# A change to a kernel

A Trainium2 kernel in raw Bass. Each change is traced through the code before it is run; then its result is given, and at the end why.

## The inputs

From the reference program:

~~~python
D_MODEL = 1024
BATCH = 1
SEQ = 512
DEPTH = 1
DEC_BATCH = 1
DEC_SEQ = 256
PAST_LEN = 128
MLA_HEADS = 8
MLA_NOPE_DIM = 64
MLA_ROPE_DIM = 32
MLA_V_DIM = 64
Q_LORA_RANK = 256
KV_LORA_RANK = 128
ROPE_THETA = 10000.0
DIFF_HEADS = 4
DIFF_HEAD_DIM = 64
MLA_WIDTH = MLA_HEADS * MLA_V_DIM
DIFF_WIDTH = DIFF_HEADS * 2 * DIFF_HEAD_DIM
MIX_WIDTH = MLA_WIDTH + DIFF_WIDTH
IN_SIZES = (Q_LORA_RANK, KV_LORA_RANK, MLA_ROPE_DIM, DIFF_WIDTH, DIFF_WIDTH, DIFF_WIDTH)
IN_WIDTH = Q_LORA_RANK + KV_LORA_RANK + MLA_ROPE_DIM + 3 * DIFF_WIDTH
N_EXPERTS = 16
N_GROUPS = 4
EXPERTS_PER_GROUP = N_EXPERTS // N_GROUPS
TOP_K = 2
D_FF_EXPERT = 512
Q_BLOCK = 128
LN_EPS = 1e-5
RMS_EPS = 1e-6
ALPHA = (2 * DEPTH) ** 0.25
BETA = (8 * DEPTH) ** -0.25
kernel_name = "hybrid_mla_diffattn_grouped_moe_encoder"
_drawn_inputs = setup_inputs
def setup_inputs(seed: int = 0) -> dict:
    key = jax.random.key(seed)
    ks = jax.random.split(key, 26)
    def nrm(k, shape, scale):
        return jax.random.normal(k, shape, jnp.float32) * scale
    return {
        'x_prompt': nrm(ks[0], (BATCH, SEQ, D_MODEL), 1.0),
        'x_sample': nrm(ks[1], (DEC_BATCH, DEC_SEQ, D_MODEL), 1.0),
        'ln0_g': 1.0 + nrm(ks[2], (D_MODEL,), 0.01),
        'ln0_b': nrm(ks[3], (D_MODEL,), 0.01),
        'w_in': nrm(ks[4], (DEPTH, D_MODEL, IN_WIDTH), D_MODEL ** -0.5),
        'g_q': 1.0 + nrm(ks[5], (DEPTH, Q_LORA_RANK), 0.01),
        'g_kv': 1.0 + nrm(ks[6], (DEPTH, KV_LORA_RANK), 0.01),
        'w_uq': nrm(ks[7], (DEPTH, Q_LORA_RANK, MLA_HEADS * (MLA_NOPE_DIM + MLA_ROPE_DIM)), Q_LORA_RANK ** -0.5),
        'w_ukv': nrm(ks[8], (DEPTH, KV_LORA_RANK, MLA_HEADS * (MLA_NOPE_DIM + MLA_V_DIM)), KV_LORA_RANK ** -0.5),
        'lam_q1': nrm(ks[9], (DEPTH, DIFF_HEAD_DIM), 0.1),
        'lam_k1': nrm(ks[10], (DEPTH, DIFF_HEAD_DIM), 0.1),
        'lam_q2': nrm(ks[11], (DEPTH, DIFF_HEAD_DIM), 0.1),
        'lam_k2': nrm(ks[12], (DEPTH, DIFF_HEAD_DIM), 0.1),
        'g_sub': 1.0 + nrm(ks[13], (DEPTH, 2 * DIFF_HEAD_DIM), 0.01),
        'w_o': nrm(ks[14], (DEPTH, MIX_WIDTH, D_MODEL), BETA * MIX_WIDTH ** -0.5),
        'ln1_g': 1.0 + nrm(ks[15], (DEPTH, D_MODEL), 0.01),
        'ln1_b': nrm(ks[16], (DEPTH, D_MODEL), 0.01),
        'w_router': nrm(ks[17], (D_MODEL, N_EXPERTS), D_MODEL ** -0.5),
        'b_router': nrm(ks[18], (N_EXPERTS,), 0.01),
        'w_gate': nrm(ks[19], (DEPTH, N_EXPERTS, D_MODEL, D_FF_EXPERT), D_MODEL ** -0.5),
        'w_up': nrm(ks[20], (DEPTH, N_EXPERTS, D_MODEL, D_FF_EXPERT), D_MODEL ** -0.5),
        'w_down': nrm(ks[21], (DEPTH, N_EXPERTS, D_FF_EXPERT, D_MODEL), BETA * D_FF_EXPERT ** -0.5),
        'ln2_g': 1.0 + nrm(ks[22], (DEPTH, D_MODEL), 0.01),
        'ln2_b': nrm(ks[23], (DEPTH, D_MODEL), 0.01),
    }
def setup_inputs(seed=0):
    import zlib
    import numpy as np
    out = dict(_drawn_inputs(seed))
    spreads = {}
    factors = {'g_q': 8.0,
     'g_kv': 8.0,
     'lam_q1': 3.614,
     'lam_k1': 8.0,
     'g_sub': 19.67,
     'ln1_b': 2.783,
     'ln2_g': 31.836,
     'ln2_b': 32.84,
     'lam_q2': 3.068,
     'lam_k2': 4.484}
    for name, (base, spread) in spreads.items():
        noise = np.random.default_rng([zlib.crc32(name.encode()), seed]).standard_normal(out[name].shape)
        drawn = base * np.exp(spread * noise) if base else spread * noise
        out[name] = __import__('jax').numpy.asarray(drawn.astype(out[name].dtype))
    for name, factor in factors.items():
        out[name] = (out[name] * factor).astype(out[name].dtype)
    return out
~~~

## The kernel

This version passes the check below. Parts that the changes do not touch are left out, as marked.

~~~python
import math
import concourse.bass as bass
from concourse import mybir
F = mybir.dt.float32
FR = mybir.dt.float32r
I32 = mybir.dt.int32
ALU = mybir.AluOpType
ACT = mybir.ActivationFunctionType
AX = mybir.AxisListType.X
P = 128
D = 1024
KD = D // P
# ... lines 13 to 27 left out
FF = 512
# ... lines 29 to 38 left out
def encoder_trunk(nc, x_prompt, x_sample, ln0_g, ln0_b, w_in, g_q, g_kv, w_uq, w_ukv, lam_q1, lam_k1,
                  lam_q2, lam_k2, g_sub, w_o, ln1_g, ln1_b, w_router, b_router, w_gate, w_up, w_down,
# ... lines 41 to 43 left out
    def at(name, kb, shape, dt=F):
        n = 1
        for s in shape[1:]:
            n *= s
        assert base + kb * KB + (2 if dt == mybir.dt.bfloat16 else 4) * n <= nc.sbuf_usable_end, name
        return nc.alloc_sbuf_tensor_at(name, list(shape), dt, offset=base + int(kb * KB))
# ... lines 50 to 63 left out
    ident = small("ident", [P, P])
# ... lines 65 to 71 left out
    psum = [nc.alloc_psum_tensor(f"bank{i}", [P, 512], F) for i in range(8)]
# ... lines 73 to 122 left out
    dqk = [[at(f"{n}{i}", ((78, 81, 84, 87), (96, 99, 114, 117))[i][j], [P, TOK], FR)
            for j, n in enumerate(("dq_h", "dq_l", "dk_h", "dk_l"))] for i in range(2)]
    dvv = [[at(f"{n}{i}", ((90, 93), (120, 123))[i][j], [P, NT, P], FR) for j, n in enumerate(("dv_h", "dv_l"))] for i in range(2)]
# ... lines 126 to 200 left out
    def wait(eng, semaphore, value):
        if not isinstance(value, int) or value > 0:
            eng.wait_ge(semaphore, value)
            if eng is nc.gpsimd and not isinstance(value, int):
                eng.sem_inc(s_passed, 1)
# ... lines 206 to 238 left out
        if h == 3:
            bank_order[4] += [("V", 1, tp) for tp in range(3)]
        if h in BLOCK_OF:
            bank_order[4].append(("B", BLOCK_OF[h], 0))
        if h + 2 < HEADS:
            bank_order[5] += [("K", h + 2, 0), ("K", h + 2, 1), ("Q", h + 2, 0), ("Q", h + 2, 1)]
        if h in BLOCK_OF:
            bank_order[5].append(("B", BLOCK_OF[h], 1))
    bank_of = {g: b for b in FILL_BANKS for g in bank_order[b]}
    nth = {g: i for b in FILL_BANKS for i, g in enumerate(bank_order[b])}
    nth_high = {g: i for b in FILL_BANKS for i, g in enumerate([g for g in bank_order[b] if g[0] != "Q"])}
    nth_q = {("Q", h, x): 2 * h + x for h in range(HEADS) for x in range(2)}
    def wait_filled(eng, g):
        eng.wait_ge(s_f[bank_of[g]], nth[g] + 1)
    def wait_high(eng, g):
        eng.wait_ge(s_fh[bank_of[g]], nth_high[g] + 1)
    def wait_released(eng, g):
        eng.wait_ge(s_fr[bank_of[g]], nth[g] + 1)
    def filled(g):
        bank = psum[bank_of[g]]
        if g[0] == "v":
            return bank[:], dv_st[g[1] % 2][0][:], dv_st[g[1] % 2][1][:]
        if g[0] == "V":
            vs = slice(2 * g[2], 2 * g[2] + 2)
            return bank[:].rearrange("p (t n) -> p t n", t=2), v_h[g[1]][:, vs, :], v_l[g[1]][:, vs, :]
        t0, n, _ = SEQS[g[2]]
        if g[0] == "B":
            return bank[:, 0:n], st_h[:, t0:t0 + n], st_l[:, t0:t0 + n]
        i = g[1] % 2
        r = slice(NOPE * i, NOPE * i + NOPE)
        return bank[r, 0:n], k_h[i][r, t0:t0 + n], k_l[i][r, t0:t0 + n]
    MT = HEADS * NT
    DT = DH * NT
    Z0 = MT + 1
    def mtile(g):
        h, i = g // NT, g % NT
        x = int(i >= NT_P)
        return h, x, SEQS[x][1], SEQS[x][2], i - NT_P * x
    def dtile(g):
        h, i = g // NT, g % NT
        x = int(i >= NT_P)
        return h, x, SEQS[x][1], SEQS[x][2], i - NT_P * x
    def unit_last(w):
        return (w // 2) * NT + (NT_P if w % 2 == 0 else NT) - 1
    def mla_free(h, x):
        return NT * (h - 2) + (NT_P if x == 0 else NT)
    B_PIECES = {2: (0, 0, 0, 7), 3: (0, 0, 7, 15), 5: (0, 0, 15, 17), 0: (-1, 0, 17, 24)}
    B_LATE = {0: (-1, 1, 0, 8), 1: (-1, 1, 8, 24)}
    KQ_SLOTS = {2: ("K", 0), 3: ("K", 1), 4: ("Q", 0), 5: ("Q", 1)}
    O_EARLY, O_LATE, O_ADDS_FIRST, O_ADDS_LAST = {}, {}, {}, {}
    for k in range(0, 4, 2):
        z = 3 + 3 * (k // 2)
        O_EARLY[z], O_LATE[z], O_ADDS_FIRST[z + 1] = ((k, 0, 6),), ((k, 6, 12),), k
        O_LATE[z + 1], O_EARLY[z + 2], O_ADDS_LAST[z + 2] = ((k + 1, 0, 6),), ((k + 1, 6, 12),), k + 1
    WO_SLOTS = {15: 0, 16: 1, 17: 2, 21: 3}
    for k in range(4, 12):
        z = 9 + 2 * (k - 4)
        O_EARLY[z], O_LATE[z], O_EARLY[z + 1], O_ADDS_LAST[z + 1] = ((k, 0, 4),), ((k, 4, 8),), ((k, 8, 12),), k
    W_BANKS = (7, 4)
    ln1g_sb = at("ln1g_sb", 30, [P, D])
    ln1b_sb = at("ln1b_sb", 34, [P, D])
    ax = [at(f"ax{i}", (38, 198)[i], [P, D]) for i in range(2)]
    x1T = at("x1T", 202, [P, KD, P])
    raw = {X: [at(f"raw{X}{i}", 78 + 16 * n + 4 * i, [P, 2 * FF]) for i in range(4)] for n, X in enumerate("GUD")}
    raw_g2 = [at(f"rawG2{i}", (70, 194, 198, 202)[i], [P, 2 * FF]) for i in range(4)]
    def raw_of(X, t, i):
        return raw_g2[i] if X == "G" and isinstance(t, int) and t == 2 else raw[X][i]
    wh_ = {X: [at(f"e{X}h{i}", kb + 4 * i, [P, 2 * FF], FR) for i in range(4)] for X, kb in (("U", 6), ("D", 38), ("G", 126))}
    wl_ = {X: [at(f"e{X}l{i}", kb + 4 * i, [P, 2 * FF], FR) for i in range(4)] for X, kb in (("U", 22), ("D", 54))}
    wl_["G"] = [at(f"eGl{i}", (142, 146, 182, 186)[i], [P, 2 * FF], FR) for i in range(4)]
    x1_rows = nc.dram_tensor("x1_rows", (TOK + P, D), F).ap()
    acc_rows = nc.dram_tensor("acc_rows", (TOK + P, D), F).ap()
    cursor = [150 * KB]
    def tmp(name, shape, dt=F):
        n = 4
        for v in shape[1:]:
            n *= v
        off = cursor[0]
        cursor[0] += (n + 31) // 32 * 32
        assert cursor[0] <= 162 * KB, name
        return nc.alloc_sbuf_tensor_at(name, list(shape), dt, offset=base + off)
    BF = mybir.dt.bfloat16
    wr_sb = tmp("wr_sb", [P, KD, NE])
    br_sb = tmp("br_sb", [P, NE])
    before = tmp("before", [P, P], BF)
    ones = tmp("ones", [P, P], BF)
    i128 = tmp("i128", [P, P], BF)
    i32a = tmp("i32a", [P, P], I32)
    itile = tmp("itile", [P, MAX_TILES])
    iexp = tmp("iexp", [P, NE])
    iexp_up = tmp("iexp_up", [P, NE])
    unit = tmp("unit", [P, NE])
    prow = tmp("prow", [P, 1])
    padrow = tmp("padrow", [P, 1])
    tile_base = tmp("tile_base", [P, 2, NT])
    sg = tmp("sg", [P, NT, NE])
    bs = tmp("bs", [P, NT, NE])
    beat = tmp("beat", [P, NT * NG, EPG, EPG])
    rank = tmp("rank", [P, NT, NE])
    top2 = tmp("top2", [P, NT, NE])
    gscore = tmp("gscore", [P, NT, NG])
    gbeat = tmp("gbeat", [P, NT, NG, NG])
    grank = tmp("grank", [P, NT * NG])
    gsel = tmp("gsel", [P, NT * NG])
    picks = tmp("picks", [P, 2, NT, NE])
    prod = tmp("prod", [P, 2, NT, NE])
    prod2 = tmp("prod2", [P, 2, NT, NE])
    member = tmp("member", [P, NT + 1, NE], BF)
    more = tmp("more", [P, NE])
    upto = tmp("upto", [P, NE])
    cnt_i = tmp("cnt_i", [P, NE], I32)
    first_more = tmp("first_more", [P, NE])
    r1 = tmp("r1", [P, NT])
    gate = tmp("gate", [P, 2, NT])
    place = tmp("place", [P, 2, NT])
    place_i = tmp("place_i", [P, 2, NT], I32)
    blk = tmp("blk", [P, 2, NT])
    low = tmp("low", [P, 2, NT])
    row_less_low = tmp("row_less_low", [P, 2, NT])
    exp_of = tmp("exp_of", [P, 2, NT])
    tile_of = tmp("tile_of", [P, 2, NT])
    idx_f = tmp("idx_f", [P, MAX_TILES])
    le = tmp("le", [1, MAX_MORE + 1, NE])
    te_f = tmp("te_f", [1, MAX_TILES])
    hot = at("hot", 162, [P, 2 * NT, P], BF)
    in_tile = at("in_tile", 165, [P, 2 * NT, MAX_TILES])
    vals = at("vals", 167, [P, 2 * NT, 2, MAX_TILES], BF)
    gate_part = at("gate_part", 172, [P, 3, 2 * NT], BF)
    gate_rest = at("gate_rest", 173, [P, 2, 2 * NT])
    gate_vals = at("gate_vals", 174, [P, 2 * NT, 3, MAX_TILES], BF)
    idx_tab = small("idx_tab", [P, MAX_TILES], I32)
    gate_tab = small("gate_tab", [P, MAX_TILES])
    tile_expert = small("tile_expert", [1, MAX_TILES], I32)
    n_more_sb = small("n_more_sb", [1, 1], I32)
    s_ln1w, s_rt = sem("ln1_weights_landed"), sem("router_weights_landed")
    s_x1 = sem("x1_ready")
    s_x1t, s_x1e, s_log = sem("x1_transposed"), sem("x1T_ready"), sem("logits")
    s_ax, s_x1st, s_stored = sem("scaled_x1"), sem("x1_stored"), [sem(f"scaled_x1_stored{i}") for i in range(2)]
    s_zrow, s_zst = sem("zero_rows"), sem("zero_rows_stored")
    s_consts = sem("router_constants")
    s_rexp, s_member, s_prefix = sem("router_exp"), sem("router_members"), sem("router_prefix")
    s_hot, s_vals, s_slots = sem("one_hots"), sem("one_hot_values"), sem("slot_table")
    s_gvals, s_gslots = sem("one_hot_gates"), sem("slot_gates")
# ... lines 382 to 392 stand in the diff
    idx_g = small("idx_g", [P, 1], I32)
    s_idxtab, s_idxg, s_gather = sem("index_table_ready"), sem("gather_index"), sem("rows_gathered")
    def gather_rows():
        nc.gpsimd.indirect_dma_start(out=xg[:], out_offset=None, in_=x1_rows,
                                     in_offset=bass.IndirectOffsetOnAxis(ap=idx_g[:, 0:1], axis=0),
                                     bounds_check=TOK + P - 1, oob_is_err=False).then_inc(s_gather, 16)
    def diff_banks(g):
        return ((0, 1), (7, 4))[g % 2]
    turned_probs = psum[5]
    def out_bank(g):
        return psum[(6, 2)[g % 2]][:, 0:P]
    def mix_parts(n, c):
        return ((mixM_h, mixM_l), (mixD_h, mixD_l))[n][0][:, c, :], ((mixM_h, mixM_l), (mixD_h, mixD_l))[n][1][:, c, :]
    def front_sync(sp):
        def load_x(t):
            src = x_prompt[0, t * P:(t + 1) * P, :] if t < NT_P else x_sample[0, (t - NT_P) * P:(t - NT_P + 1) * P, :]
            sp.dma_start(res[:, t, :], src).then_inc(s_x[t], 16)
        def load_block(b):
            if b >= 2:
                wait_filled(sp, ("B", b - 2, 1))
            sp.dma_start(wb_raw[b % 2][:].rearrange("p (c n) -> p c n", c=KD), w_in_v[:, :, block_cols(b)]).then_inc(s_wb[b % 2], 16)
        def load_q_weights(p):
            if p >= 2:
                wait_filled(sp, ("Q", 2 * p - 3, 1))
            else:
                sp.wait_ge(s_c, NT)
            sp.dma_start(mq_raw[p % 2][:], w_uq_v[:, :, 2 * p:2 * p + 2, :]).then_inc(s_mq[p % 2], 16)
        def store_x(t):
            sp.wait_ge(s_xln, t + 1)
            sp.dma_start(xln_rows[t * P:(t + 1) * P, :], res[:, t, :]).then_inc(s_xst, 16)
        def store_v(t):
            wait_released(sp, ("v", t))
            for j in range(2):
                sp.dma_start(dv_rows[j][t * P:(t + 1) * P, :], f32(dv_st[t % 2][j][:])).then_inc(s_vst[t % 2], 16)
        def store_block(b):
            wait_released(sp, ("B", b, 0))
            wait_released(sp, ("B", b, 1))
            for j, t in enumerate((st_h, st_l)):
                sp.dma_start(dqk_rows[j][b], f32(t[:])).then_inc(s_bst, 16)
        def load_diff(h):
            for j in range(4):
                sp.dma_start(f32(dqk[h % 2][j][:]), dqk_rows[j % 2][2 * h + j // 2]).then_inc(s_dop[h % 2], 16)
            for j in range(2):
                sp.dma_start(f32(dvv[h % 2][j][:]), dv_rows[j][:, h * P:(h + 1) * P].rearrange("(t p) n -> p t n", p=P)
                             ).then_inc(s_dop[h % 2], 16)
        def load_wo(n):
            for c in range(4):
                sp.dma_start(wo_raw[n][c][:], w_o[0, (4 * n + c) * P:(4 * n + c + 1) * P, :]).then_inc(s_wo[n], 16)
        load_x(0)
        sp.dma_start(ln_g[:], bcast(ln0_g, D)).then_inc(s_lng, 16)
        sp.dma_start(ln_b[:], bcast(ln0_b, D)).then_inc(s_lnb, 16)
        for i in range(2):
            cs = slice(4 * i, 4 * i + 4)
            sp.dma_start(wc_raw[:, cs, :], w_in_v[:, cs, 0:CW]).then_inc(s_wc[i], 16)
            if i == 0:
                load_x(1)
        for i in range(2):
            cs = slice(4 * i, 4 * i + 4)
            sp.dma_start(wv_raw[:, cs, :], w_in_v[:, cs, CW + 2 * DW:CW + 3 * DW]).then_inc(s_wv[i], 16)
            load_x(2 + i)
# ... lines 453 to 460 left out
        for i, v in enumerate((lam_q1, lam_k1, lam_q2, lam_k2)):
# ... lines 462 to 514 left out
    def front_pe(pe):
        def transpose_x(t):
            pe.wait_ge(s_xln, t + 1)
            for hf in range(2):
                q = 2 * t + hf
                wait(pe, s_tl, q - 1)
                for j in range(4):
                    c = 4 * hf + j
                    last = nc.tensor.transpose(psum[q % 2][:, j * P:(j + 1) * P], res[:, t, c * P:(c + 1) * P], ident[:])
# ... lines 524 to 529 left out
        def highs_first(pairs):
            return [p for i, p in enumerate(pairs) if i % 3 < 2] + pairs[2::3]
# ... lines 532 to 576 left out
        def turn_c(p):
# ... lines 578 to 584 left out
            for i in range(nt):
                t = t0 // P + i
                src = craw[:, t, j * P:(j + 1) * P] if j < 3 else krd[:, t, :, :].rearrange("p a n -> p (a n)")
                last = nc.tensor.transpose(psum[6 + p % 2][:, i * P:(i + 1) * P], src, ident[:])
# ... lines 589 to 639 left out
        def turn_probs(g):
# ... lines 641 to 644 left out
            for j in range(mtile(g)[3]):
                js = slice(j * P, (j + 1) * P)
                t = nc.tensor.transpose(psum[2 + g % 2][:, js], me[g % NME][:, js], ident[:])
            t.then_inc(m_pt, 1)
        def product(w, js):
# ... lines 650 to 657 left out
            pairs = three([(v_h[h // 4][:, t, vs], v_l[h // 4][:, t, vs], pT_h[x][:, j, :], pT_l[x][:, j, :])
                           for j, t in enumerate(range(SEQS[x][0] // P, SEQS[x][0] // P + nk))])
# ... lines 660 to 703 left out
        def diff_turn_probs(g):
# ... lines 705 to 708 left out
            for j in range(dtile(g)[3]):
                js = slice(j * P, (j + 1) * P)
                t = nc.tensor.transpose(turned_probs[:, js], pp[g % 2][:, js], ident[:])
# ... lines 712 to 723 left out
        def diff_turn_output(g):
            pe.wait_ge(s_osb, g + 1)
            nc.tensor.transpose(out_bank(g), o_sb[g % 2][:], ident[:]).then_inc(s_ot, 1)
# ... lines 727 to 1053 left out
    def front_pool(pool):
# ... lines 1055 to 1065 left out
        def low(out, raw, hi):
            return nc.gpsimd.tensor_tensor(out, raw, f32(hi), ALU.subtract)
# ... lines 1068 to 1112 left out
        nc.gpsimd.memset(ident[:], 0.0).then_inc(s_ident, 1)
        nc.gpsimd.memset(minus_half[:], -0.5).then_inc(s_ident, 1)
        pool.wait_ge(s_ident, 2)
        nc.gpsimd.affine_select(out=ident[:], in_=ident[:], compare_op=ALU.not_equal, fill=1.0, base=0,
# ... lines 1117 to 1153 left out
    def front_dve(dve):
# ... lines 1155 to 1178 left out
        def c_variance(t):
            dve.wait_ge(s_cq, 2 * t + 2)
            for i, n in enumerate((QR, KVR)):
# ... lines 1182 to 1368 left out
                ln_shift(t + 1)
            c_variance(t - 1)
            if t != 4:
                low(("v", (0, 1, None, 2)[t - 2]))
            if t == 2:
                dve.wait_ge(s_const, CONSTS)
                lv = lam_in[:].rearrange("p (a b) n -> p a b n", b=2)
                then(nc.vector.tensor_tensor(lam_prod[:], lv[:, :, 0, :], lv[:, :, 1, :], ALU.mult))
                nc.vector.reduce_sum(lam_s[:], lam_prod[:], axis=AX).then_inc(s_lam, 1)
            if t == 4:
                dve.wait_ge(s_lam, 2)
                then(nc.vector.tensor_tensor(lam_col[:], lam_e[:, 0:1], lam_e[:, 1:2], ALU.subtract))
                nc.vector.tensor_scalar_add(lam_col[:], lam_col[:], LAM_INIT).then_inc(s_lam, 1)
                dve.wait_ge(s_const, CONSTS)
                nc.vector.tensor_scalar_mul(gsub_col[:], gsub_col[:], 1.0 - LAM_INIT)
            if t == NT - 1:
                rotate(0)
        c_normed(4)
        c_variance(5)
        c_normed(5)
        rotate(1)
        low(("v", 3))
        c_low(0)
        c_low(1)
        c_low(2)
        c_low(3)
        low(("v", 4))
        low(("v", 5))
        for p in range(4, 8):
            c_low(p)
        low(("B", 0, 0))
        low(("B", 0, 1))
        low(("K", 0, 0))
        low(("K", 0, 1))
        q_rotated(0, 0)
        q_rotated(0, 1)
        low(("V", 0, 0))
        low(("V", 0, 1))
        low(("K", 1, 0))
        maximum(0)
        low(("K", 1, 1))
        low(("V", 0, 2))
        q_rotated(1, 0)
        maximum(1)
        reciprocal(0)
        low(("B", 1, 0))
        maximum(2)
        reciprocal(1)
        q_rotated(1, 1)
        for s in range(MT + 3):
            if s == 1:
                low(("B", 1, 1))
            mla_slot(s)
            if s >= Z0 - 4:
                diff_slot(s - Z0)
        for z in range(MT + 3 - Z0, DT + 4):
            diff_slot(z)
    with nc.Block() as block:
        @block.sync
        def _(sp):
# ... lines 1429 to 1435 stand in the diff
            sp.wait_ge(s_pv, DT)
# ... lines 1437 to 1451 stand in the diff
                sp.dma_start(acc_rows[t * P:(t + 1) * P, :], ax[t % 2][:]).then_inc(s_stored[t % 2], 16)
            sp.wait_ge(s_zst, 32)
            for i in range(2):
                sp.wait_ge(s_stored[i], 16 * (NT // 2))
# ... lines 1456 to 1467 stand in the diff
            def turn_x1(t):
                pe.wait_ge(s_x1, t + 1)
                pe.wait_ge(s_bias, 2 * DT)
                wait(pe, s_x1e, 2 * t)
                for hf in range(2):
                    for j in range(4):
                        c = 4 * hf + j
                        last = nc.tensor.transpose(psum[hf][:, j * P:(j + 1) * P], res[:, t, c * P:(c + 1) * P], ident[:])
                    last.then_inc(s_x1t, 1)
            def logits(t):
                pe.wait_ge(s_x1e, 2 * t + 2)
                pe.wait_ge(s_rt, 32)
                pe.wait_ge(s_y, 12)
                for c in range(KD):
                    last = nc.tensor.matmul(psum[2][:, t * NE:(t + 1) * NE], x1T[:, c, :], wr_sb[:, c, :],
                                            start=(c == 0), stop=(c == KD - 1))
                last.then_inc(s_log, 1)
            for k in range(16, 18):
                front_o_part(k, 0, 12)
            turn_x1(0)
            for t in range(3, NT):
                front_o_part(12 + 2 * t, 0, 12)
                front_o_part(13 + 2 * t, 0, 12)
                logits(t - 3)
                turn_x1(t - 2)
            logits(NT - 3)
            turn_x1(NT - 2)
            logits(NT - 2)
            turn_x1(NT - 1)
            logits(NT - 1)
            pe.wait_ge(s_member, 1)
            pe.wait_ge(s_consts, 1)
            pe.wait_ge(s_y, 24)
            m = member[:].rearrange("p t e -> p (t e)")
            nc.tensor.matmul(psum[3][:, 0:(NT + 1) * NE], before[:], m, start=True, stop=False)
            for d in range(1, NT + 1):
                last = nc.tensor.matmul(psum[3][:, d * NE:(NT + 1) * NE], ones[:], m[:, 0:(NT + 1 - d) * NE], start=False,
                                        stop=(d == NT))
            last.then_inc(s_prefix, 1)
            pe.wait_ge(s_vals, 1)
            for n in range(2 * NT):
                pe.wait_ge(s_hot, n + 1)
                last = nc.tensor.matmul(psum[5][:, 0:2 * MAX_TILES], hot[:, n, :], vals[:, n].rearrange("p a b -> p (a b)"),
                                        start=(n == 0), stop=(n == 2 * NT - 1))
            last.then_inc(s_slots, 1)
            pe.wait_ge(s_gvals, 1)
            for n in range(2 * NT):
                last = nc.tensor.matmul(psum[7][:, 0:3 * MAX_TILES], hot[:, n, :],
                                        gate_vals[:, n].rearrange("p a b -> p (a b)"), start=(n == 0), stop=(n == 2 * NT - 1))
            last.then_inc(s_gslots, 1)
        @block.scalar
        def _(act):
# ... lines 1520 to 1526 stand in the diff
                if t == NT - 1:
                    act.wait_ge(s_o, 24)
                    high0("G", range(3))
                act.wait_ge(s_x1, t + 1)
                if t >= 2:
                    act.wait_ge(s_stored[t % 2], 16 * (t // 2))
                for hf in range(2):
                    act.wait_ge(s_x1t, 2 * t + hf + 1)
                    wait(act, s_log, t)
                    nc.scalar.activation(x1T[:, 4 * hf:4 * hf + 4, :], psum[hf][:].rearrange("p (c n) -> p c n", c=4),
                                         ACT.Copy).then_inc(s_x1e, 1)
                if t == NT - 1:
                    high0("G", range(3, 4))
                nc.scalar.activation(ax[t % 2][:], res[:, t, :], ACT.Copy, scale=ALPHA).then_inc(s_ax, 1)
            act.wait_ge(s_log, NT)
            nc.scalar.activation(sg[:], psum[2][:, 0:NT * NE].rearrange("p (t e) -> p t e", t=NT), ACT.Exp,
                                 scale=-1.0).then_inc(s_rexp, 1)
            act.wait_ge(s_x1st, 16 * NT)
            act.wait_ge(s_ax, NT)
            act.wait_ge(s_x1t, 2 * NT)
            high0("U", range(4))
            act.wait_ge(s_stored[0], 16 * (NT // 2))
            high0("D", range(4))
        @block.gpsimd
        def _(pool):
            n = [0]
            def done(ins):
                n[0] += 1
                ins.then_inc(s_pool2, 1)
                pool.wait_ge(s_pool2, n[0])
            s_pool2 = sem("router_pool_step")
            front_pool(pool)
            pool.wait_ge(s_pv, DT)
            nc.gpsimd.memset(ax[1][:], 0.0).then_inc(s_zrow, 1)
            done(nc.gpsimd.memset(before[:], 1.0))
            nc.gpsimd.memset(ones[:], 1.0)
            nc.gpsimd.memset(unit[:], 1.0)
            nc.gpsimd.memset(beat[:], 0.0)
            nc.gpsimd.memset(gbeat[:], 0.0)
            nc.gpsimd.memset(member[:], 0.0)
            done(nc.gpsimd.affine_select(out=before[:], in_=before[:], compare_op=ALU.is_gt, fill=0.0, base=0,
                                         pattern=[[1, P]], channel_multiplier=-1))
            def counted(dst, pattern, base0, mult):
                w = 1
                for _, k in pattern:
                    w *= k
                done(nc.gpsimd.iota(i32a[:, 0:w], pattern=pattern, base=base0, channel_multiplier=mult))
                done(nc.gpsimd.tensor_copy(dst, i32a[:, 0:w]))
            counted(i128[:], [[1, P]], 0, 0)
            counted(itile[:], [[1, MAX_TILES]], 0, 0)
            counted(iexp[:], [[1, NE]], 0, 0)
            counted(iexp_up[:], [[1, NE]], 1 - NE, 0)
            counted(prow[:], [[1, 1]], 0, 1)
            counted(padrow[:], [[1, 1]], TOK, 1)
            counted(tile_base[:].rearrange("p a t -> p (a t)"), [[0, 2], [P, NT]], -TOK, 0)
            nc.gpsimd.memset(te_f[:], 0.0).then_inc(s_consts, 1)
            for t in range(NT):
                pool.wait_ge(s_var, NT + t + 1)
                nc.gpsimd.tensor_tensor(rstd[:, t:t + 1], mv[:, t, 1:2], minus_half[:, 0:1], ALU.pow).then_inc(s_rstd, 1)
# ... lines 1586 to 1592 left out
        def _(dve):
# ... lines 1594 to 1612 left out
            for i in range(4):
                dve.wait_ge(s_hi["G"], i + 1)
                nc.vector.tensor_tensor(wl_["G"][i][:], raw["G"][i][:], f32(wh_["G"][i][:]), ALU.subtract).then_inc(s_lo["G"], 1)
# ... lines 1616 to 1713 left out
            then(tt(prod[:].rearrange("p a t e -> p a (t e)"), picks[:].rearrange("p a t e -> p a (t e)"), scores, ALU.mult))
            dve.wait_ge(s_slots, 1)
            then(ts(idx_f[:], psum[5][:, 0:MAX_TILES], padrow[:], None, ALU.add))
            tt(idx_tab[:], idx_f[:], psum[5][:, MAX_TILES:2 * MAX_TILES], ALU.add).then_inc(s_idxtab, 1)
            a = step(tt(le[:], upto[0:1, :].unsqueeze(1).to_broadcast([1, MAX_MORE + 1, NE]),
                        itile[0:1, 0:MAX_MORE + 1].unsqueeze(2).to_broadcast([1, MAX_MORE + 1, NE]), ALU.is_le))
            b = step(reduce(flat(gate), both(prod), axis=AX, op=ALU.add))
            dve.wait_ge(s_dve, a)
            reduce(te_f[:, NE:MAX_TILES], le[:], axis=AX, op=ALU.add)
            a = step(nc.vector.tensor_copy(te_f[:, 0:NE], iexp[0:1, :]))
            dve.wait_ge(s_dve, b)
            b = step(tt(r1[:], gate[:, 0, :], gate[:, 1, :], ALU.add))
            dve.wait_ge(s_dve, a)
            a = step(nc.vector.tensor_scalar_min(te_f[:], te_f[:], NE - 1.0))
            dve.wait_ge(s_dve, b)
            b = step(nc.vector.reciprocal(r1[:], r1[:]))
            dve.wait_ge(s_dve, a)
            nc.vector.tensor_copy(tile_expert[:], te_f[:])
            nc.vector.tensor_copy(n_more_sb[:], upto[0:1, NE - 1:NE])
            dve.wait_ge(s_dve, b)
            then(tt(gate[:], gate[:], r1[:].unsqueeze(1).to_broadcast([P, 2, NT]), ALU.mult))
            then(nc.vector.tensor_copy(gate_part[:, 0, :], flat(gate)))
            then(tt(gate_rest[:, 0, :], flat(gate), gate_part[:, 0, :], ALU.subtract))
            then(nc.vector.tensor_copy(gate_part[:, 1, :], gate_rest[:, 0, :]))
            then(tt(gate_rest[:, 1, :], gate_rest[:, 0, :], gate_part[:, 1, :], ALU.subtract))
            then(nc.vector.tensor_copy(gate_part[:, 2, :], gate_rest[:, 1, :]))
            for j in range(3):
                last = tt(gate_vals[:, :, j, :], in_tile[:], gate_part[:, j, :].unsqueeze(2).to_broadcast(full), ALU.mult)
            last.then_inc(s_gvals, 1)
    s_ln2w = sem("ln2_weights_landed")
    ln2g_sb = at("ln2g_sb", 150, [P, D])
    ln2b_sb = at("ln2b_sb", 154, [P, D])
    gsil = at("gsil", 170, [P, FF])
    hid = at("hid", 172, [P, FF])
    hT_h = at("hT_h", 174, [P, FF], FR)
    hT_l = at("hT_l", 176, [P, FF], FR)
    yg = at("yg", 178, [P, D])
    xgT_h = at("xgT_h", 162, [P, KD, P], FR)
    xgT_l = at("xgT_l", 166, [P, KD, P], FR)
    idx_s = small("idx_s", [P, 1], I32)
    gate_col = small("gate_col", [P, 1])
    s_used = {X: sem(f"e{X}_used") for X in "GUD"}
    used0 = {"G": 0, "U": 0, "D": 4}
    s_idxs, s_gcol, s_scatter = sem("scatter_index"), sem("gate_column"), sem("rows_added")
    s_tx, s_xh, s_xl = sem("xg_transposed"), sem("xgT_high"), sem("xgT_low")
    s_silu, s_hid = sem("silu"), sem("hidden")
    s_ht, s_hh, s_hl = sem("hidden_transposed"), sem("hT_high"), sem("hT_low")
    s_yg, s_gtab = sem("expert_rows"), sem("gate_table_ready")
    s_acc = s_x
    def first_iteration(t):
        return isinstance(t, int) and t == 1
    def iterate(eng, iteration):
        count = eng.value_load(n_more_sb[0:1, 0:1], min_val=0, max_val=MAX_MORE) + NE
        iteration(1, False)
        with eng.Fori(2, count - 1) as t:
            iteration(t, False)
        iteration(count - 1, True)
        return count
    with nc.Block() as block:
        @block.sync
# ... lines 1774 to 1791 stand in the diff
                load("U", t + 1)
                load("G", t + 2)
                load("D", t + 1)
            load("U", count - 1)
            load("D", count - 1)
            sp.dma_start(ln2g_sb[:], bcast(ln2_g[0], D)).then_inc(s_ln2w, 16)
            sp.dma_start(ln2b_sb[:], bcast(ln2_b[0], D)).then_inc(s_ln2w, 16)
            sp.wait_ge(s_scatter, 16 * count)
            for t in range(NT):
                sp.dma_start(res[:, t, :], acc_rows[t * P:(t + 1) * P, :]).then_inc(s_acc[t], 16)
# ... lines 1802 to 1808 stand in the diff
                for hf in range(2):
                    for j in range(4):
                        c = 4 * hf + j
                        last = nc.tensor.transpose(psum[4 + hf][:, j * P:(j + 1) * P], xg_chunk(c), ident[:])
                    last.then_inc(s_tx, 1)
            def inner(X, t, units):
                out = psum["GU".index(X)][:]
                for i in units:
                    if i == 0:
                        wait(pe, s_silu if X == "G" else s_hid, t)
                    wait(pe, s_xl, 2 * t + 1 + i // 2)
                    wait(pe, s_lo[X], 4 * t + i + 1)
                    for j in range(2):
                        c, cs = 2 * i + j, slice(j * FF, (j + 1) * FF)
                        nc.tensor.matmul(out, xgT_h[:, c, :], wh_[X][i][:, cs], start=(c == 0), stop=False)
# ... lines 1824 to 1834 stand in the diff
                wait(pe, s_yg, t)
                for c in range(4):
                    wait(pe, s_lo["D"], 4 * t + c + 1)
                    cs = slice(c * P, (c + 1) * P)
                    for n in range(2):
                        out, ns = psum[2 + n][:], slice(n * FF, (n + 1) * FF)
                        nc.tensor.matmul(out, hT_h[:, cs], wh_["D"][c][:, ns], start=(c == 0), stop=False)
                        nc.tensor.matmul(out, hT_l[:, cs], wh_["D"][c][:, ns], start=False, stop=False)
                        last = nc.tensor.matmul(out, hT_h[:, cs], wl_["D"][c][:, ns], start=False, stop=(c == 3))
                    last.then_inc(s_used["D"], 1)
            def iteration(t, last):
                inner("G", t, (0, 1))
                turn_h(t - 1)
                inner("G", t, (2, 3))
                down(t - 1)
                if not last:
                    turn_x(t + 1)
                inner("U", t, range(4))
            pe.sem_inc(s_used["D"], used0["D"])
            turn_x(0)
            inner("G", 0, range(4))
            turn_x(1)
            inner("U", 0, range(4))
            count = iterate(pe, iteration)
            turn_h(count - 1)
            down(count - 1)
        @block.scalar
# ... lines 1862 to 1868 stand in the diff
                wait(act, s_tx, 2 * t + hf + 1)
                wait(act, s_used["U"], 4 * t - 2 + 2 * hf)
                nc.scalar.activation(xgT_h[:, 4 * hf:4 * hf + 4, :], psum[4 + hf][:].rearrange("p (c n) -> p c n", c=4),
                                     ACT.Copy).then_inc(s_xh, 1)
            def silu(t):
                wait(act, s_used["G"], 4 * t + 4)
                wait(act, s_hid, t)
                nc.scalar.activation(gsil[:], psum[0][:], ACT.Silu).then_inc(s_silu, 1)
            def h_high(t):
                wait(act, s_ht, t + 1)
                wait(act, s_used["D"], used0["D"] + 4 * t)
                nc.scalar.activation(hT_h[:], psum[6][:], ACT.Copy).then_inc(s_hh, 1)
            def rows(t):
                wait(act, s_used["D"], used0["D"] + 4 * t + 4)
                wait(act, s_gcol, t + 1)
                wait(act, s_scatter, 16 * t)
                nc.scalar.activation(yg[:, 0:FF], psum[2][:], ACT.Copy, scale=gate_col[:])
                nc.scalar.activation(yg[:, FF:D], psum[3][:], ACT.Copy, scale=gate_col[:]).then_inc(s_yg, 1)
            def iteration(t, last):
                x_high(t, 1)
                if not first_iteration(t):
                    high("D", t - 1, (2, 3))
                h_high(t - 1)
                high("U", t)
                silu(t)
                if not last:
                    high("G", t + 1)
                rows(t - 1)
                high("D", t, (0, 1))
                if not last:
                    x_high(t + 1, 0)
            x_high(0, 0)
            x_high(0, 1)
            silu(0)
            high("G", 1)
            x_high(1, 0)
            count = iterate(act, iteration)
            high("D", count - 1, (2, 3))
            h_high(count - 1)
            rows(count - 1)
        @block.vector
        def _(dve):
            def low_part(X, t, units=range(4)):
                for i in units:
                    wait(dve, s_hi[X], 4 * t + i + 1)
                    nc.vector.tensor_tensor(wl_[X][i][:], raw_of(X, t, i)[:], f32(wh_[X][i][:]), ALU.subtract).then_inc(s_lo[X], 1)
            def x_low(t, hf):
                wait(dve, s_xh, 2 * t + hf + 1)
                hs = slice(4 * hf, 4 * hf + 4)
                nc.vector.tensor_tensor(xgT_l[:, hs, :], psum[4 + hf][:].rearrange("p (c n) -> p c n", c=4),
                                        f32(xgT_h[:, hs, :]), ALU.subtract).then_inc(s_xl, 1)
            def hidden(t):
                wait(dve, s_silu, t + 1)
                wait(dve, s_used["U"], 4 * t + 4)
                wait(dve, s_ht, t)
                nc.vector.tensor_tensor(hid[:], gsil[:], psum[1][:], ALU.mult).then_inc(s_hid, 1)
            def h_low(t):
                wait(dve, s_hh, t + 1)
                nc.vector.tensor_tensor(hT_l[:], psum[6][:], f32(hT_h[:]), ALU.subtract).then_inc(s_hl, 1)
            def iteration(t, last):
# ... lines 1929 to 1938 left out
                if not last:
                    low_part("G", t + 1)
# ... lines 1941 to 1949 left out
            low_part("G", 1)
# ... lines 1951 to 1960 left out
        def _(pool):
            def gather(t):
                wait(pool, s_gather, 16 * t)
                nc.gpsimd.tensor_copy(idx_g[:], idx_tab[:, bass.ds(t, 1)]).then_inc(s_idxg, 1)
# ... lines 1965 to 1967 left out
            def add_rows(t):
                wait(pool, s_yg, t)
                nc.gpsimd.tensor_copy(gate_col[:], gate_tab[:, bass.ds(t, 1)]).then_inc(s_gcol, 1)
                wait(pool, s_scatter, 16 * t)
                nc.gpsimd.tensor_copy(idx_s[:], idx_tab[:, bass.ds(t, 1)]).then_inc(s_idxs, 1)
                wait(pool, s_idxs, t + 1)
                wait(pool, s_yg, t + 1)
                pool.indirect_dma_start(out=acc_rows, out_offset=bass.IndirectOffsetOnAxis(ap=idx_s[:, 0:1], axis=0),
# ... lines 1976 to 2065 left out
_INS = ["x_prompt", "x_sample", "ln0_g", "ln0_b", "w_in", "g_q", "g_kv", "w_uq", "w_ukv", "lam_q1", "lam_k1",
        "lam_q2", "lam_k2", "g_sub", "w_o", "ln1_g", "ln1_b", "w_router", "b_router", "w_gate", "w_up",
        "w_down", "ln2_g", "ln2_b"]
# ... lines 2069 to 2083 left out
~~~

## The check

Each version is built for the chip and then run in the instruction-level simulator with its race detector on. The run must end, and the outputs must be finite and agree with the reference within bounds. A version can fail by a data race, a semaphore race, a deadlock, NaN or inf, wrong values, a read of memory that it has not written, or a refusal by the build. The simulator fills memory that was never written with NaN and refuses most reads of bytes that still belong to an earlier tile.

## Change 1, to the kernel above

~~~diff
--- before.py
+++ after.py
@@ -382,11 +382,16 @@
     s_hi = {X: sem(f"e{X}_high") for X in "GUD"}
     s_lo = {X: sem(f"e{X}_low") for X in "GUD"}
     s_raw = {X: [sem(f"raw{X}{i}_landed") for i in range(4)] for X in "GUD"}
-    def unit_src(X, e, i):
+    raw_pair = {X: [at(f"pair{X}{h}", 78 + 16 * n + 8 * h, [P, 4 * FF]) for h in range(2)] for n, X in enumerate("GUD") if n}
+    def pair_src(X, e, h):
         if X == "D":
-            return w_down[0, bass.ds(e, 1), i * P:(i + 1) * P, :].rearrange("a p n -> p (a n)")
-        w = w_gate if X == "G" else w_up
-        return w[0, bass.ds(e, 1), 2 * i * P:(2 * i + 2) * P, :].rearrange("a (p c) n -> p (a c n)", c=2)
+            return w_down[0, bass.ds(e, 1), 2 * h * P:(2 * h + 2) * P, :].rearrange("a (p c) n -> p (a c n)", c=2)
+        return w_up[0, bass.ds(e, 1), 4 * h * P:(4 * h + 4) * P, :].rearrange("a (p c) n -> p (a c n)", c=4)
+    def gate_src(e, i):
+        rows = w_gate[0, bass.ds(e, 1), 4 * (i // 2) * P:(4 * (i // 2) + 4) * P, :].rearrange("a (p c) n -> p a c n", c=4)
+        return rows[:, :, 2 * (i % 2):2 * (i % 2) + 2, :].rearrange("p a c n -> p (a c n)")
+    def landed(X, i):
+        return s_raw[X][i if X == "G" else i // 2]
     def unit_dst(X, i, t=0):
         return raw_of(X, t, i)[:]
     xg = at("xg", 190, [P, D])
@@ -1429,7 +1434,7 @@
             front_sync(sp)
             sp.wait_ge(s_pv, 3 * NT)
             for i in range(3):
-                sp.dma_start(unit_dst("G", i), unit_src("G", 0, i)).then_inc(s_raw["G"][i], 16)
+                sp.dma_start(unit_dst("G", i), gate_src(0, i)).then_inc(s_raw["G"][i], 16)
             sp.wait_ge(s_o, 12)
             sp.dma_start(ln1g_sb[:], bcast(ln1_g[0], D)).then_inc(s_ln1w, 16)
             sp.dma_start(ln1b_sb[:], bcast(ln1_b[0], D)).then_inc(s_ln1w, 16)
@@ -1437,15 +1442,15 @@
             sp.dma_start(wr_sb[:], w_router.rearrange("(c p) n -> p c n", p=P)).then_inc(s_rt, 16)
             sp.dma_start(br_sb[:], bcast(b_router, NE)).then_inc(s_rt, 16)
             for X in "UD":
-                for i in range(4):
-                    sp.dma_start(unit_dst(X, i), unit_src(X, 0, i)).then_inc(s_raw[X][i], 16)
+                for h in range(2):
+                    sp.dma_start(raw_pair[X][h][:], pair_src(X, 0, h)).then_inc(s_raw[X][h], 16)
             sp.wait_ge(s_zrow, 1)
             sp.dma_start(x1_rows[TOK:TOK + P, :], ax[1][:]).then_inc(s_zst, 16)
             sp.dma_start(acc_rows[TOK:TOK + P, :], ax[1][:]).then_inc(s_zst, 16)
             for t in range(NT):
                 if t == NT - 1:
                     sp.wait_ge(s_o, 24)
-                    sp.dma_start(unit_dst("G", 3), unit_src("G", 0, 3)).then_inc(s_raw["G"][3], 16)
+                    sp.dma_start(unit_dst("G", 3), gate_src(0, 3)).then_inc(s_raw["G"][3], 16)
                 sp.wait_ge(s_x1, t + 1)
                 sp.dma_start(x1_rows[t * P:(t + 1) * P, :], res[:, t, :]).then_inc(s_x1st, 16)
                 sp.wait_ge(s_ax, t + 1)
@@ -1456,12 +1461,12 @@
             sp.wait_ge(s_x1st, 16 * NT)
             for i in range(4):
                 sp.wait_ge(s_lo["G"], i + 1)
-                sp.dma_start(unit_dst("G", i), unit_src("G", 1, i)).then_inc(s_raw["G"][i], 16)
+                sp.dma_start(unit_dst("G", i), gate_src(1, i)).then_inc(s_raw["G"][i], 16)
             sp.wait_ge(s_o, 24)
             sp.wait_ge(s_log, NT)
             for i in range(4):
                 sp.wait_ge(s_raw["G"][i], 32)
-                sp.dma_start(unit_dst("G", i, 2), unit_src("G", 2, i)).then_inc(s_raw["G"][i], 16)
+                sp.dma_start(unit_dst("G", i, 2), gate_src(2, i)).then_inc(s_raw["G"][i], 16)
         @block.tensor
         def _(pe):
             front_o_part = front_pe(pe)
@@ -1520,7 +1525,7 @@
             front_act(act)
             def high0(X, units):
                 for i in units:
-                    act.wait_ge(s_raw[X][i], 16)
+                    act.wait_ge(landed(X, i), 16)
                     nc.scalar.activation(wh_[X][i][:], raw[X][i][:], ACT.Copy).then_inc(s_hi[X], 1)
             act.wait_ge(s_zst, 32)
             for t in range(NT):
@@ -1774,18 +1779,21 @@
         def _(sp):
             def load(X, t):
                 e = sp.value_load(tile_expert[0:1, bass.ds(t, 1)], min_val=0, max_val=NE - 1)
-                for i in range(4):
+                for i in range(4) if X == "G" else (1, 3):
                     sp.wait_ge(s_lo[X], 4 * t + i - 3)
-                    sp.dma_start(unit_dst(X, i), unit_src(X, e, i)).then_inc(s_raw[X][i], 16)
+                    if X == "G":
+                        sp.dma_start(unit_dst(X, i), gate_src(e, i)).then_inc(s_raw[X][i], 16)
+                    else:
+                        sp.dma_start(raw_pair[X][i // 2][:], pair_src(X, e, i // 2)).then_inc(s_raw[X][i // 2], 16)
             for X in "UD":
-                for i in range(4):
-                    sp.wait_ge(s_lo[X], i + 1)
-                    sp.dma_start(unit_dst(X, i), unit_src(X, 1, i)).then_inc(s_raw[X][i], 16)
+                for h in range(2):
+                    sp.wait_ge(s_lo[X], 2 * h + 2)
+                    sp.dma_start(raw_pair[X][h][:], pair_src(X, 1, h)).then_inc(s_raw[X][h], 16)
             load("U", 2)
             for i in range(4):
                 sp.wait_ge(s_raw["G"][i], 48)
                 sp.wait_ge(s_lo["G"], 4 + i + 1)
-                sp.dma_start(unit_dst("G", i), unit_src("G", 3, i)).then_inc(s_raw["G"][i], 16)
+                sp.dma_start(unit_dst("G", i), gate_src(3, i)).then_inc(s_raw["G"][i], 16)
             load("D", 2)
             count = sp.value_load(n_more_sb[0:1, 0:1], min_val=0, max_val=MAX_MORE) + NE
             with sp.Fori(2, count - 2) as t:
@@ -1802,7 +1810,7 @@
         @block.tensor
         def _(pe):
             def xg_chunk(c):
-                return xg[:].rearrange("p (i m j) -> p i j m", i=4, j=2)[:, c // 2, c % 2, :]
+                return xg[:].rearrange("p (h m k) -> p h k m", h=2, k=4)[:, c // 4, c % 4, :]
             def turn_x(t):
                 wait(pe, s_gather, 16 * t + 16)
                 wait(pe, s_xl, 2 * t)
@@ -1824,11 +1832,13 @@
                         nc.tensor.matmul(out, xgT_l[:, c, :], wh_[X][i][:, cs], start=False, stop=False)
                         last = nc.tensor.matmul(out, xgT_h[:, c, :], wl_[X][i][:, cs], start=False, stop=(c == KD - 1))
                     last.then_inc(s_used[X], 1)
+            def hid_chunk(c):
+                return hid[:].rearrange("p (h m k) -> p h k m", h=2, k=2)[:, c // 2, c % 2, :]
             def turn_h(t):
                 wait(pe, s_hid, t + 1)
                 wait(pe, s_hl, t)
                 for j in range(4):
-                    last = nc.tensor.transpose(psum[6][:, j * P:(j + 1) * P], hid[:, j * P:(j + 1) * P], ident[:])
+                    last = nc.tensor.transpose(psum[6][:, j * P:(j + 1) * P], hid_chunk(j), ident[:])
                 last.then_inc(s_ht, 1)
             def down(t):
                 wait(pe, s_hl, t + 1)
@@ -1862,7 +1872,7 @@
         def _(act):
             def high(X, t, units=range(4)):
                 for i in units:
-                    wait(act, s_raw[X][i], 16 * t + 16)
+                    wait(act, landed(X, i), 16 * t + 16)
                     wait(act, s_used[X], used0[X] + 4 * t + i - 3)
                     nc.scalar.activation(wh_[X][i][:], raw_of(X, t, i)[:], ACT.Copy).then_inc(s_hi[X], 1)
             def x_high(t, hf):
~~~

### Trace

1. Hunks in order.
 - Hunk 1: `unit_src` is replaced by `raw_pair` (U, D), `pair_src`, `gate_src` and `landed`.
 - Hunks 2 to 4: first-block SP loads use them. G stays at four units on `s_raw["G"][0..3]`; U and D become two DMAs on `s_raw[X][0..1]`.
 - Hunk 5: `high0` waits on `landed(X, i)`.
 - Hunk 6: second-block `load`, the tile-1 loads of U and D, and the tile-3 load of G.
 - Hunks 7 and 8: `xg_chunk` gets stride 4; `hid_chunk` feeds `turn_h` at stride 2, into PSUM bank 6.
 - Hunk 9: `high` waits on `landed(X, i)`.

2. Addresses. For U, n=1, so `raw_pair["U"][h]` starts at 94 + 8h KiB. Each holds 4·512 floats, 8192 bytes, covering 94–102 and 102–110. `raw["U"][i]` starts at 94 + 4i, so pair 0 is exactly units 0 and 1, and pair 1 is units 2 and 3. For D, n=2: pairs at 110 and 118, units at 110, 114, 118, 122. G is filtered out by `if n`. No byte is newly covered. ACT and DVE read `raw[X][i]`, written under the pair's name at the same addresses. Column j of unit i is column 1024·(i%2)+j of its pair.

3. Which rows sit in U? Pair h takes rows 512h to 512h+511 with `(p c)`, c=4, so partition p holds rows 512h+4p+k, k=0..3, each 512 columns. Unit i holds k = 2(i%2) and 2(i%2)+1. `inner` uses c = 2i+j with column slice j·FF, so matmul chunk c has h = c//4 and k = c%4. Check c=5: i=2, j=1, h=1, k=1, rows 512+4p+1.

4. Does xg agree? `"p (h m k) -> p h k m", h=2, k=4` gives index 512h+4m+k; c=5 reads 512+4m+1. That equals the U row on partition m. First (c=0: 4m) and last (c=7: 512+4m+3) agree as well. `turn_x` puts c = 4hf+j into bank 4+hf, and `x_high` copies it to `xgT_h[:, 4*hf:4*hf+4]`, so chunk numbering is kept.

5. Is G in the same order, given that it stays split by four? `gate_src(e, i)` takes rows 512(i//2)+4p+c, then c from 2(i%2) to 2(i%2)+1. For i=3: rows 512+4p+2 and +3, chunks 6 and 7. The result is `[128, 1024]`, matching `unit_dst`. All printed G loads (tiles 0, 1, 2, 3, and `load`) call `gate_src`, so no G tile keeps the old order.

6. Is the gate view legal? The merge `p a c n -> p (a c n)` has a of size 1, and c stride 512 meets n length 512, so it merges to one run of 1024 floats per partition, with partition stride 2048. The dynamic index e enters through `bass.ds(e, 1)` before the slice; the slice adds a constant. The SBUF side is plain `[P, 1024]`, and partitions come from dim 0. Nothing here runs past the weight: the last row is 512+508+3 = 1023.

7. D. `pair_src("D", e, h)` holds rows 256h+2p+c with 1024 columns each. Unit i = 2h+c lands in the c-th 4 KiB, so `wh_["D"][c]` has rows 256(c//2)+2p+c%2. `hid_chunk(c)` reads hid index 256(c//2)+2m+c%2. For c=3 both give 256+2p+1. `turn_h` writes chunk j at `j * P` and `down` reads `hT_h[:, c*P:(c+1)*P]` with `wh_["D"][c]`. Hidden columns come from `inner` in natural order, since W's columns are not permuted. The contraction agrees.

8. Semaphore values for U and D. Tile 0: +16 on `s_raw[X][0]` and `[1]`; `high0` waits 16. Tile 1 raises each to 32; `high("U", 1)` waits 32 on index i//2. Tile t gives 16t+16, one increment per tile and pair. Could two DMAs on one semaphore be in flight and fill each other's count? The Trainium skill's DMA page warns of exactly that. The tile t+1 DMA is issued after `s_lo` covers tile t; `low_part` waits on `s_hi`, and `high` waits on the full count of tile t. The earlier DMA has therefore landed.

9. WAR on the pair. In `load`, i=1 waits `s_lo[X] >= 4t-2`, and i=3 waits 4t. For U, t=2: 6 and 8. Tile 1's units 0 and 1 bring the count to 5 and 6, so 6 means both are read by DVE; DVE's subtraction waits for ACT's high of that unit, so ACT's read is ordered too. For tile 1: waits 2 and 4, covering units 0,1 and 2,3 of tile 0. The last trip, t = count-1, has the same form. DVE's U and D calls are partly among left-out lines, but the count meaning is that of the unchanged G and `high` formulas.

10. Does the later wait for pair 0 close a cycle? Previously unit 0's reload needed only unit 0's low; now it needs unit 1's. For D, ACT issues `high("D", t, (0, 1))` together, and units 2,3 in the next trip. Pair 0 of tile t+1 needs low units 0,1 of tile t, whose data came in one DMA already landed. Pair 1 needs 4(t+1), the same final wait as the former loop. SP still passes U, G, D in that order, so what follows each `load` is gated by the same last value. At tile 2: U waits 8, then G tile 3, then D waits 8; tile 1's D units 2,3 go high in ACT's trip 2, which needs U tile 2 and G tile 3, both issued before that D wait. No cycle is formed.

11. First-block reuse. The U and D pair loads sit where the unit loads sat, after the unchanged `sp.wait_ge(s_pv, DT)`. The pairs cover the same bytes as the units, so earlier tenants such as `dqk` at 96–102 and 114–120 and `dvv` at 120–126 get no weaker ordering. `s_raw["U"][2]`, `[3]` and D's are simply never raised; no printed line waits on them, since both `high` and `high0` use `landed`.

12. Transposes of strided fp32: free-dim steps of 4 and 2 elements on SBUF reads, 128 elements each, staying inside `xg` (max 1023) and `hid` (max 511). Partition step is unchanged and the output is still 128 columns in one bank. The waits `s_gather`, `s_hid`, `s_hl` are untouched, and the whole of `hid` is ordered by `s_hid`.

13. Weighing. No fault was found in ordering, counts, addresses or contraction order. The riskiest new access is the pair-0 reload over two units; `sp.wait_ge(s_lo[X], 4 * t + i - 3)` with i=1 closes it. The remaining doubt is the slice of a dynamically indexed view in `gate_src`. A pass is expected.

Verdict before the run: it passes the check (chance of passing: 88 in 100).

### Result

The version read memory that it had not written, or went out of bounds.

~~~text
RuntimeError: Attempt to read data for sbuf tensor rawU0_203 (id: 160) accessed memory that's potentially conflicting with
  - pairU0_291 (line 49, 
~~~

## Trying a fix

The message, cut after its first conflict, refuses a read made under rawU0_203 because its bytes may conflict with pairU0_291, placed through line 49 in `at`. Change 1 fills U through `raw_pair["U"][0]`, at 94 to 102 KiB, but `high0` still reads `raw[X][i][:]`. For U, unit 0 that is another tensor, at 94 to 98 KiB. The DMA write makes the pair the owner of the bytes, and matching addresses do not pass that ownership to rawU0. The new `raw_pair` line set this off. A repair must make every reader name the tensor that the DMA wrote. `high0`, `high` and `low_part`, the last two through `raw_of`, share the slip for U and D. Rebinding `raw["U"]` and `raw["D"]` to column slices of the pairs mends all of them, and likely any left-out reader.

~~~diff
--- before.py
+++ after.py
@@ -384,4 +384,6 @@
     s_raw = {X: [sem(f"raw{X}{i}_landed") for i in range(4)] for X in "GUD"}
     raw_pair = {X: [at(f"pair{X}{h}", 78 + 16 * n + 8 * h, [P, 4 * FF]) for h in range(2)] for n, X in enumerate("GUD") if n}
+    for X in "UD":
+        raw[X] = [raw_pair[X][i // 2][:, 2 * FF * (i % 2):2 * FF * (i % 2) + 2 * FF] for i in range(4)]
     def pair_src(X, e, h):
         if X == "D":
~~~

Units 2h and 2h+1 become columns 0 to 1023 and 1024 to 2047 of pair h, so readers and the DMA name one tensor, with bytes and counts unchanged. The old U and D tensors are never written or read. The entries are now views, so `[:]` must also work on a view. A left-out line that needs a tensor handle, or a second fault behind this early stop, would still fail the run. These risks look small. Chance of passing: 86 in 100.

The patched version passed the check.

The run confirms the patch. The deciding uncertainty, `[:]` on a view, held, and the pair loads and strided transposes passed together, no hunk tested alone. The patch only quiets the check: the same instructions touch the same bytes under the same waits, and the patched version was not run on a chip. It adds no order and gives up no part of the change. The first U and D allocations stay behind unused; dropping them would be tidier.

## Why change 1 failed

The rule is the check's own: it refuses most reads of bytes that still belong to an earlier tile, and it goes by allocation. Before the change `unit_dst` returned `raw_of(X, t, i)[:]`, so DMA and reader shared one tensor. Only the checker objects: `at` fixes the address, the Trainium skill's SBUF page describes an operand as a start address with steps and counts, and `landed` makes the read wait for the DMA.

The trace in hindsight. Step 2 had the fact in hand and closed it wrongly: "written under the pair's name at the same addresses". It took equal addresses for one memory in the eyes of the check. After the change no printed line writes `raw["U"]` or `raw["D"]`, while `high0` and `high` still read them. Asking who writes each of those tensors under its own name would have shown the fault.

Step 13 therefore ranked the wrong access as riskiest. The slice of a dynamically indexed view in `gate_src`, which it left as a doubt, built and ran in the patched version.

The address sums of step 2 and the contraction orders of steps 3 to 7 recount correctly.

To carry over. When a change writes a buffer through a new allocation placed over existing ones, check that every read of the data so written uses that allocation or a slice of it; under this check, equal addresses and correct waits do not make two separately allocated names interchangeable.
